# A change to a kernel

A Trainium2 kernel in raw Bass. Each change is traced through the code before it is run; then its result is given, and at the end why.

## The inputs

From the reference program:

~~~python
D_MODEL = 2048
BATCH = 1
SEQ = 512
DEPTH = 1
CHUNK = 64
HEAD_DIM = 64
SWA_Q_HEADS = D_MODEL // 128
SWA_KV_HEADS = SWA_Q_HEADS // 4
SWA_WINDOW = 128
SWA_WINDOW_CHUNKS = SWA_WINDOW // CHUNK
SB_HEADS = D_MODEL // 128
SB_BLOCK = 128
N_MEM = 256
X_HEADS = 4
X_HEAD_DIM = 128
FFN_HIDDEN = -(-8 * D_MODEL // 768) * 256
ROPE_THETA = 10000.0
NORM_EPS = 1e-6
NEG_INF = -1e30
SWA_Q_W = SWA_Q_HEADS * HEAD_DIM
SWA_KV_W = SWA_KV_HEADS * HEAD_DIM
SB_W = SB_HEADS * HEAD_DIM
IN_SPLITS = (SWA_Q_W, SWA_Q_W + SWA_KV_W, SWA_Q_W + 2 * SWA_KV_W,
             SWA_Q_W + 2 * SWA_KV_W + SB_W, SWA_Q_W + 2 * SWA_KV_W + 2 * SB_W)
IN_WIDTH = SWA_Q_W + 2 * SWA_KV_W + 3 * SB_W
kernel_name = "hybrid_swa_sink_stickbreaking_gated_block"
_drawn_inputs = setup_inputs
def setup_inputs(seed: int = 0) -> dict:
    key = jax.random.key(seed)
    ks = jax.random.split(key, 24)
    f32 = jnp.float32
    def w(k, shape, fan_in):
        return jax.random.normal(k, shape, f32) * (fan_in ** -0.5)
    def gain(k, shape):
        return 1.0 + 0.02 * jax.random.normal(k, shape, f32)
    x = jax.random.normal(ks[0], (BATCH, SEQ, D_MODEL), f32)
    mem = jax.random.normal(ks[1], (BATCH, N_MEM, D_MODEL), f32)
    offset = jax.random.randint(ks[2], (BATCH, 1), 0, 4096, dtype=jnp.int32)
    positions = (jnp.arange(SEQ, dtype=jnp.int32)[None, :] + offset).astype(jnp.int32)
    return {
        "x": x,
        "mem": mem,
        "positions": positions,
        "norm_mix_g": gain(ks[3], (DEPTH, D_MODEL)),
        "w_in": w(ks[4], (DEPTH, D_MODEL, IN_WIDTH), D_MODEL),
        "sinks": 0.5 * jax.random.normal(ks[5], (DEPTH, SWA_Q_HEADS), f32),
        "w_branch_a": w(ks[6], (DEPTH, SWA_Q_W, D_MODEL), SWA_Q_W),
        "w_branch_b": w(ks[7], (DEPTH, SB_W, D_MODEL), SB_W),
        "w_gate": w(ks[8], (DEPTH, D_MODEL, 2 * D_MODEL), D_MODEL),
        "b_gate": 0.02 * jax.random.normal(ks[9], (DEPTH, 2 * D_MODEL), f32),
        "w_out": w(ks[10], (DEPTH, D_MODEL, D_MODEL), D_MODEL),
        "norm_cross_g": gain(ks[11], (DEPTH, D_MODEL)),
        "norm_mem_g": gain(ks[12], (DEPTH, D_MODEL)),
        "w_xq": w(ks[13], (DEPTH, D_MODEL, X_HEADS * X_HEAD_DIM), D_MODEL),
        "w_xkv": w(ks[14], (DEPTH, D_MODEL, 2 * X_HEADS * X_HEAD_DIM), D_MODEL),
        "w_xo": w(ks[15], (DEPTH, X_HEADS * X_HEAD_DIM, D_MODEL), X_HEADS * X_HEAD_DIM),
        "norm_ffn_g": gain(ks[16], (DEPTH, D_MODEL)),
        "w_gu": w(ks[17], (DEPTH, D_MODEL, 2 * FFN_HIDDEN), D_MODEL),
        "w_down": w(ks[18], (DEPTH, FFN_HIDDEN, D_MODEL), FFN_HIDDEN),
        "final_norm_g": gain(ks[19], (D_MODEL,)),
    }
def setup_inputs(seed=0):
    import zlib
    import numpy as np
    out = dict(_drawn_inputs(seed))
    spreads = {}
    factors = {'norm_mix_g': 6.066,
     'sinks': 8.0,
     'b_gate': 8.0,
     'norm_cross_g': 8.0,
     'norm_mem_g': 8.0,
     'norm_ffn_g': 4.146,
     'final_norm_g': 2.915}
    for name, (base, spread) in spreads.items():
        noise = np.random.default_rng([zlib.crc32(name.encode()), seed]).standard_normal(out[name].shape)
        drawn = base * np.exp(spread * noise) if base else spread * noise
        out[name] = __import__('jax').numpy.asarray(drawn.astype(out[name].dtype))
    for name, factor in factors.items():
        out[name] = (out[name] * factor).astype(out[name].dtype)
    return out
~~~

## The kernel

This version passes the check below. Parts that the changes do not touch are left out, as marked.

~~~python
import numpy as np
from contextlib import ExitStack, contextmanager
import concourse.bass as bass
from concourse import mybir
P = 128
D = 2048
S = 512
KT = D // P
HD = 64
HALF = HD // 2
SWA_HEADS, SWA_KV = D // 128, D // 128 // 4
SWA_W, KV_W = SWA_HEADS * HD, SWA_KV * HD
# ... lines 13 to 38 left out
MIXES = (FFN // P - DIRECT) // 2
MIX_UNITS = 8
U_MIX = U_FFN + 4 * DIRECT
U_DOWN = U_MIX + MIX_UNITS * MIXES
# ... lines 43 to 69 left out
ROPED_FOR = tuple(max(ROPED.index(f"q{2 * d + 1}"), ROPED.index(f"k{2 * d // 4}")) + 1 for d in range(DUOS))
# ... lines 71 to 84 left out
READ_STEPS = 3
FREED_BY = {1: 1, 3: 2, 5: 3}
TOLD = (0, 2, 4)
INLINE = 10, 11
ORDER = [*INLINE, *(p for p in range(1, MIXES + 1) if p not in INLINE), 0]
UPS_STORED = [1 + sum(q not in INLINE for q in range(1, p + 1)) for p in range(MIXES + 1)]
# ... lines 91 to 93 left out
    def at(self, k=0):
# ... lines 95 to 111 left out
def block_kernel(nc, w, xT, xN, memT, params, rope_const, pos, out):
# ... lines 113 to 115 left out
    with ctx:
        def sb(name, shape, dt, stack=ctx):
            return stack.enter_context(nc.sbuf_tensor(name, shape, dt))
        def sem(name):
            return ctx.enter_context(nc.semaphore(name))
# ... lines 121 to 127 left out
        rstd = sb("rstd", [P, S], F32)
# ... lines 129 to 159 left out
        with ExitStack() as a:
            sb("place_of_t_hi", [P, KT, S], F32, a)
            cg = sb("cg", [P, 2, S], F32, a)
            cu = sb("cu", [P, 2, S], F32, a)
# ... lines 164 to 171 left out
            va = sb("va", [P, QT + SHIFTED, KV_W], F32, a)
            qa = sb("qa", [P, 8 * P], F32, a)
            pr = [sb(f"pr{n}", [P, 8, P], F32, a) for n in range(2)]
            stat_a = sb("stat_a", [P, 2, 6, 8], F32, a)
        mem_stat = sb("mem_stat", [P, NM], F32)
        qx = sb("qx", [P, XH, S], F32)
        with ExitStack() as a:
            mem = sb("mem", [P, KT, NM], F32, a)
        with ExitStack() as a:
            kx = sb("kx", [P, XH, NM], F32, a)
            vx = sb("vx", [P, 2, XH * XD], F32, a)
            s_x = sb("s_x", [P, 4, NM], F32, a)
            pt_x = sb("pt_x", [P, 2, S], F32, a)
        gt, sg = cg[:, 0, :], cu[:, 0, :]
        va_t = tuple(pr[0][:, 4 * n:4 * n + 4, :].rearrange("p a b -> p (a b)") for n in range(2))
        pos_t = qa[:, 0:S]
        gate_b, gate_a = (scaled, vt), (pos_t, rb)
        diag = sq_sum
        square_tmp = (gt, sg)
        acc = [ctx.enter_context(nc.psum_tensor(f"acc{n}", [P, S], F32)) for n in range(2)]
        both_ps = ctx.enter_context(nc.psum_tensor("ps", [P, 6 * S], F32))
        ps = [both_ps[:, 3 * S * n:3 * S * (n + 1)] for n in range(2)]
        raw_in = [sem(f"raw_in{n}") for n in range(RING)]
        hi_done, lo_done = sem("hi_done"), sem("lo_done")
        unit_done = sem("unit_done")
        half_done = sem("half_done")
        acc_free = sem("acc_free")
        par_in, pos_in, mem_in = sem("par_in"), sem("pos_in"), sem("mem_in")
        x_in = [sem(f"x_in{n}") for n in range(KT // X_TILES)]
        const_ready = sem("const_ready")
        x_tokens_in = [sem(f"x_tokens_in{t}") for t in range(QT)]
        token_squared, diag_ready, rstd_in = sem("token_squared"), sem("diag_ready"), sem("rstd_in")
        h_hi, h_lo = sem("h_hi"), sem("h_lo")
        mg_hi, mg_lo = sem("mg_hi"), sem("mg_lo")
        mem_hi, mem_lo = sem("mem_hi"), sem("mem_lo")
        cross_squared, cross_summed = sem("cross_squared"), sem("cross_summed")
        squared, squares_added = sem("squared"), sem("squares_added")
        sq_ready, sq_done = sem("sq_ready"), sem("sq_done")
        stat_done, std_ready, rstd_ready = sem("stat_done"), sem("std_ready"), sem("rstd_ready")
        z_done, a_turned, pv_done = sem("z_done"), sem("a_turned"), sem("pv_done")
        zb_ready, p_ready, sums_ready = sem("zb_ready"), sem("p_ready"), sem("sums_ready")
        soft_ready = sem("soft_ready")
        u_ready, a_ready, a_hi_done, a_lo_done = (sem(n) for n in ("u_ready", "a_ready", "a_hi_done", "a_lo_done"))
        o_hi_done = sem("o_hi_done")
        ps_free = sem("ps_free")
        qk_hi_done, qk_lo_done = sem("qk_hi_done"), sem("qk_lo_done")
        tr_done, v_hi_done, va_ready = sem("tr_done"), sem("v_hi_done"), sem("va_ready")
        sig_ready, mix_ready = sem("sig_ready"), sem("mix_ready")
        ang_ready, trig_ready = sem("ang_ready"), sem("trig_ready")
        rot_ready, qa_ready = sem("rot_ready"), sem("qa_ready")
        s_done, max_ready, exp_ready, prob_ready = (sem(n) for n in ("s_done", "max_ready", "exp_ready", "prob_ready"))
        ptr_done, pt_ready = sem("ptr_done"), sem("pt_ready")
        hid_hi, hid_lo = sem("hid_hi"), sem("hid_lo")
# ... lines 225 to 230 stand in the diff
        x_back = [sem(f"x_back{n}") for n in range(KT // X_TILES)]
        x_gained, t_made, t_hi_done, t_lo_done = (sem(n) for n in ("x_gained", "t_made", "t_hi_done", "t_lo_done"))
        sums_made = sem("sums_made")
        gated, hid_made, products_read = sem("gated"), sem("hid_made"), sem("products_read")
        products_done = sem("products_done")
        gate_t = nc.dram_tensor("gate_t", (FFN // P // 2, P, 2, S), F32).ap()
        up_t = nc.dram_tensor("up_t", (FFN // P // 2, P, 2, S), F32).ap()
        x_spill = nc.dram_tensor("x_spill", (P, KT, S), F32).ap()
        piece_done, gained = sem("piece_done"), sem("gained")
        out_ready, stored = sem("out_ready"), sem("stored")
        act_step, dve_step = sem("act_step"), sem("dve_step")
        def act_tile(k):
            return act_hi[:, k, :], act_lo[:, k, :]
        def hc_tile(k):
            return act_tile(k) if k < UK else (act2_hi[:, k - UK, :], act2_lo[:, k - UK, :])
        def o_tile(k):
            return o_hi[:, k, :], o_lo[:, k, :]
        def act2_tile(k):
            return act2_hi[:, k, :], act2_lo[:, k, :]
        mem_hi_v = act_hi[:, UK:KT, :].rearrange("p a (b n) -> p (a b) n", n=NM)
        mem_lo_v = act_lo[:, UK:KT, :].rearrange("p a (b n) -> p (a b) n", n=NM)
        def mem_tile(k):
            return mem_hi_v[:, k, :], mem_lo_v[:, k, :]
        def late_bank(i):
            n = i - FIRST_DONE
            return ps[0][:, S * n:S * (n + 1)] if n < 3 else ps[1][:, S * (n - 2):S * (n - 1)] if n < 5 else acc[n % 2] \
                if n < 7 else ps[0][:, 0:S]
        def f(ap):
            return ap.bitcast(F32)
        def blocks(ap):
# ... lines 261 to 266 stand in the diff
            return raw[:, 2 * (n % 4):2 * (n % 4) + 2, :].rearrange("p r (b c) -> p (r b) c", b=4)
        def mix_half(hi, n):
            if n % 3 == 0:
                return (wm_hi if hi else wm_lo)[:]
            ring = (w_hi if hi else w_lo)[:].rearrange("p r (b c) -> p (r b) c", b=4)
            return ring[:, 7 * (n % 3 - 1):7 * (n % 3), :]
        def hid_part(slot, b):
            return slice(UK + GROUP * slot + b, UK + GROUP * slot + b + 2)
        def sig_tmp(b):
            return (cg, cu)[b // 2][:]
        def bank(n, i):
            if i == 0:
                return acc[n][:]
            return both_ps[:, S * (i - 1):S * i]
        def two_banks(t, h):
            return both_ps[:, 2 * S * t:2 * S * (t + 1)].rearrange("p (a s) -> p a s", a=2)[:, :, SH * h:SH * (h + 1)]
        def swa_rows(d, hf, n):
            rows, bank = slice(HD * n, HD * n + HD), slice(S * n, S * (n + 1))
            return (rows, slice(2 * d, 2 * d + 2), slice(2 * P * hf, 2 * P * (hf + 1))), (rows, bank)
        block = ctx.enter_context(nc.Block())
        @block.sync
        def _(sp):
            def weights(n):
                if n >= RING:
                    sp.wait_ge(lo_done, n - RING + 1)
                sp.dma_start(raw[:, n % RING, :], w[n, :, :]).then_inc(raw_in[n % RING], 16)
            def features(c):
                part = slice(X_TILES * c, X_TILES * (c + 1))
                sp.dma_start(x[:, part, :], xT[:, part, :]).then_inc(x_in[c], 16)
            def tokens(t):
                sp.dma_start(x_tokens[:, t, :], xN[:, t, :]).then_inc(x_tokens_in[t], 16)
            weights(0)
            features(0)
            weights(1)
            weights(2)
            for c in range(1, 4):
                features(c)
            tokens(0)
            tokens(1)
            weights(3)
            features(4)
            features(5)
            tokens(2)
            features(6)
            features(7)
            weights(4)
            tokens(3)
            for n in range(RING + 1, 2 * RING):
                weights(n)
            def ring(first, end):
                with sp.Fori(first, end) as i:
                    for s in range(RING):
                        sp.wait_ge(lo_done, i * RING + (s - RING + 1))
                        sp.dma_start(raw[:, s, :], w[i * RING + s, :, :]).then_inc(raw_in[s], 16)
# ... lines 321 to 344 left out
            for n in range(MIX_UNITS * MIXES):
                if n == 2:
                    sp.wait_ge(unit_done, U_MIX - 1)
                elif n != 3:
# ... lines 349 to 351 left out
            def hidden_in(g, parts=range(0, GROUP, 2)):
                for b in parts:
# ... lines 354 to 356 left out
                    if g:
                        sp.wait_ge(up_stored, 16 * UPS_STORED[p])
# ... lines 359 to 375 left out
            for n in range(5, UNITS - U_DOWN):
                late_weights(n)
                if n < 8:
                    x_in_again(n)
                g, at = divmod(n - 5, KT // 2)
                if at == 0 and g and g + 1 < GROUPS:
                    sp.wait_ge(unit_done, U_DOWN + KT // 2 * g)
                    hidden_in(g + 1)
            for n, (h, first, end) in enumerate(SCALED):
                tiles_, cols = slice(first, end), slice(SH * h, SH * (h + 1))
                sp.wait_ge(out_ready, n + 1)
                sp.dma_start(out[tiles_, :, cols].rearrange("m p s -> p m s"), x[:, tiles_, cols]).then_inc(stored, 16)
            sp.wait_ge(stored, 16 * len(SCALED))
        @block.gpsimd
        def _(pool):
            step = Tally()
            def link(ins):
                ins.then_inc(sq_ready, 1)
                step.add()
                pool.wait_ge(sq_ready, step.at())
            link(nc.gpsimd.memset(ident[:], 0.0))
            link(nc.gpsimd.affine_select(out=ident[:], in_=ident[:], compare_op=ALU.not_equal, fill=1.0,
                                         base=0, pattern=[[-1, P]], channel_multiplier=1))
            nc.gpsimd.memset(ones[:], 1.0).then_inc(const_ready, 1)
            nc.gpsimd.memset(eps_t[:], EPS).then_inc(const_ready, 1)
            link(nc.gpsimd.memset(sb_mask[:], 0.0))
            for j in range(QT):
                d = sb_mask[:, SB_OFF[j]:SB_OFF[j] + P]
                last = nc.gpsimd.affine_select(out=d, in_=d, compare_op=ALU.is_gt, fill=NEG, base=0,
                                               pattern=[[1, P]], channel_multiplier=-1)
            last.then_inc(const_ready, 1)
            def squares(tile, tmp, total):
                link(nc.gpsimd.tensor_tensor(tmp, tile, tile, ALU.mult))
                link(nc.gpsimd.tensor_tensor(total, total, tmp, ALU.add))
            pool.wait_ge(mem_in, 16)
            link(nc.gpsimd.memset(mem_stat[:], 0.0))
            with repeat(pool, KT, [(step, 2)]) as m:
                squares(mem[:, m, :], rstd[:, 0:NM], mem_stat[:])
            nc.gpsimd.tensor_copy(mem_stat[:, 0:1], mem_stat[:, 0:1]).then_inc(sq_done, 1)
            pool.wait_ge(acc_free, A_OUT + KT + 1)
            link(nc.gpsimd.memset(sq_sum[:], 0.0))
            with repeat(pool, KT, [(step, 2)]) as m:
                pool.wait_ge(acc_free, m + (A_OUT + KT + 1))
                squares(x[:, m, :], rstd[:], sq_sum[:])
            nc.gpsimd.tensor_copy(sq_sum[:, 0:1], sq_sum[:, 0:1]).then_inc(sq_done, 1)
            pool.wait_ge(acc_free, A_XO + 1)
            link(nc.gpsimd.memset(sq_sum[:], 0.0))
            for m in range(KT):
                pool.wait_ge(cross_squared, m + 1)
                nc.gpsimd.tensor_tensor(sq_sum[:], sq_sum[:], square_tmp[m % 2], ALU.add)\
                    .then_inc(cross_summed, 1)
                pool.wait_ge(cross_summed, m + 1)
            for n in range(MIX_UNITS * MIXES):
                part = mix_raw(n)
                pool.wait_ge(mix_in[n % 4], 16 * (n // 4 + 1))
                link(nc.gpsimd.tensor_tensor(part[:, 4, :], part[:, 0, :], part[:, 1, :], ALU.subtract))
# ... lines 432 to 437 stand in the diff
                    hidden = over_lo[:, tiles_, :]
                    pool.wait_ge(sig_made, len(INLINE) + 2 * (g - 1) + b // 2 + 1)
                    link(nc.gpsimd.tensor_tensor(hidden, hidden, sig_tmp(b), ALU.mult))
                    pool.wait_ge(up_scaled, 2 * (g - 1) + b // 2 + 1)
                    nc.gpsimd.tensor_tensor(hidden, hidden, over_hi[:, tiles_, :], ALU.mult).then_inc(hid_mixed, 1)
        @block.scalar
        def _(act):
            act.dma_start(par[:], params).then_inc(par_in, 16)
            hd, step, pair, out_no, tr = Tally(), Tally(), Tally(), Tally(), Tally()
            def link(ins):
                ins.then_inc(act_step, 1)
                step.add()
                act.wait_ge(act_step, step.at())
            converted = Tally()
            def convert(ahead=RING - 1):
                s = converted.n % RING
                loop = [(i, st // RING) for i, st in converted.loops]
                turn = converted.n // RING + 1 - (MIX_UNITS * MIXES // RING if converted.n >= U_DOWN else 0)
                for i, st in loop:
                    turn = i * st + turn
                act.wait_ge(raw_in[s], turn * 16)
                if converted.loops or converted.n >= RING:
                    act.wait_ge(unit_done, converted.at(-ahead))
                nc.scalar.activation(w_hi[:, s, :], raw[:, s, :], ACT.Copy).then_inc(hi_done, 1)
                converted.add()
            def units(n=1):
                for _ in range(n):
                    convert()
            def token_square(t):
                act.wait_ge(x_tokens_in[t], 16)
                nc.scalar.activation(x_tokens[:, t, :], x_tokens[:, t, :], ACT.Square,
                                     accum_out=token_stat[:, 0, t:t + 1]).then_inc(token_squared, 1)
            nc.scalar.preload_act_table_set("sqrt_and_others")
            convert()
            act.wait_ge(par_in, 16)
            for m in range(KT):
                if m % X_TILES == 0:
                    act.wait_ge(x_in[m // X_TILES], 16)
                nc.scalar.activation(act_hi[:, m, :], x[:, m, :], ACT.Copy,
                                     scale=par[:, G_MIX + m:G_MIX + m + 1]).then_inc(h_hi, 1)
                if m == X_TILES - 1:
                    units(2)
                if m == UK - 1:
                    token_square(0)
                    token_square(1)
                    units()
                if m == UK + 3:
                    token_square(2)
            units()
            token_square(3)
            act.wait_ge(token_squared, QT)
            act.wait_ge(const_ready, 3)
            nc.scalar.activation(token_stat[:, 1, :], token_stat[:, 0, :], ACT.Sqrt, bias=eps_t[:, 0:1],
# ... lines 491 to 544 left out
            nc.scalar.activation(rstd[:], ps[0][:, 0:S], ACT.Copy).then_inc(rstd_in, 1)
# ... lines 546 to 686 left out
            std(2, ps[0], rstd, S)
# ... lines 688 to 743 left out
                    act.wait_ge(sums_made, i + 1)
                    act.wait_ge(unit_done, converted.n - 2)
                    nc.scalar.activation(mix_half(True, i), mix_raw(i)[:, 1:8, :], ACT.Copy).then_inc(hi_done, 1)
                    converted.add()
            def store_gate(p):
                act.dma_start(gate_t[p, :, :, :], cg[:]).then_inc(gate_stored, 16)
            def store_up(p):
                act.dma_start(up_t[p, :, :, :], cu[:]).then_inc(up_stored, 16)
            def direct_copy(dst):
                act.wait_ge(unit_done, U_FFN + 2 * (out_no.n - A_FFN + 1))
                out_no.add()
                nc.scalar.activation(dst, acc[(out_no.n - 1) % 2][:], ACT.Copy).then_inc(acc_free, 1)
            def hidden_high(slot, b):
                part = hid_part(slot, b)
                act.wait_ge(hid_mixed, mixed_no.at(1))
                mixed_no.add()
                nc.scalar.activation(act_hi[:, part, :], over_lo[:, part, :], ACT.Copy).then_inc(hid_hi, 1)
            def sigmoid_high(slot, b):
                if b == 0:
                    act.wait_ge(gate_stored, 16 * (MIXES + 1))
                else:
                    act.wait_ge(up_stored, 16 * UPS_STORED[MIXES])
                act.wait_ge(gate_scaled, sig_no.at(1))
                nc.scalar.activation(sig_tmp(b), over_lo[:, hid_part(slot, b), :], ACT.Sigmoid).then_inc(sig_made, 1)
                sig_no.add()
            mixed_no, sig_no = Tally(), Tally(len(INLINE))
            units()
            act.wait_ge(h_lo, 3 * KT)
            act.wait_ge(x_spilled[0], 64)
            x_gain([*range(4), *range(UK, UK + 4)])
            act.wait_ge(x_spilled[1], 64)
            x_gain([*range(4, UK), *range(UK + 4, KT)])
            act.wait_ge(cross_summed, KT)
            direct_copy(cg[:, 0, :])
            units()
            std(4, ps[0], rstd, S)
            nc.scalar.preload_act_table_set("sigmoid_and_others")
            mixed_high(0)
            units()
            mixed_high(1)
            units()
            direct_copy(cu[:, 0, :])
            units()
            mix_convert()
            direct_copy(cg[:, 1, :])
            mix_convert()
            direct_copy(cu[:, 1, :])
            act.wait_ge(acc_free, A_DOWN)
            store_gate(0)
            store_up(0)
            mix_convert(3)
            for p in range(1, MIXES + 1):
                inline, last = p in INLINE, p == MIXES
# ... lines 797 to 802 stand in the diff
                    act.wait_ge(products_read, READ_STEPS * (2 * p - 1))
                    store_gate(p)
                if last:
                    mix_convert()
                    for b in range(0, GROUP, 2):
                        if b:
                            convert(1)
                        act.wait_ge(hid_in_first[b // 2], 16)
                        nc.scalar.activation(act_hi[:, hid_part(0, b), :], over_lo[:, hid_part(0, b), :], ACT.Copy)\
                            .then_inc(hid_hi, 1)
                    convert(1)
                    convert(2)
                else:
                    mix_convert(4)
                if inline:
                    act.wait_ge(hid_made, INLINE.index(p) + 1)
                    store_gate(p)
                else:
                    act.wait_ge(products_read, READ_STEPS * 2 * p)
                    store_up(p)
                if not last:
                    mix_convert(1 if inline else 2)
            def group(slot):
                units(3)
                sigmoid_high(slot, 0)
                units()
                hidden_high(slot, 0)
                units()
                sigmoid_high(slot, 2)
                units()
                hidden_high(slot, 2)
                units(2)
            def final_piece(i):
                read_out()
                if 2 < i < ALL_DONE:
                    act.wait_ge(squares_added, i - 2 - (i > FIRST_DONE))
                m, cols = PIECES[i]
                dst = square_tmp[i % 2] if i else sq_sum
                nc.scalar.activation(dst[:, cols], x[:, m, cols], ACT.Square).then_inc(squared, 1)
                act.wait_ge(squared, i + 1)
                nc.scalar.activation(x[:, m, cols], x[:, m, cols], ACT.Copy,
                                     scale=par[:, G_FINAL + m:G_FINAL + m + 1]).then_inc(gained, 1)
            def final_std(h):
                cols = slice(SH * h, SH * (h + 1))
                act.wait_ge(stat_done, 5 + h)
                nc.scalar.activation(rstd[:, cols], ps[1][:, cols], ACT.Sqrt, bias=eps_t[:, 0:1],
                                     scale=1.0 / D).then_inc(std_ready, 1)
            with repeat(act, (GROUPS - 1) // 2, [(converted, KT), (mixed_no, 4), (sig_no, 4)]):
                group(1)
                group(0)
            out_no.add(KT * (GROUPS - 1))
            nc.scalar.preload_act_table_set("sqrt_and_others")
            for i in range(ALL_DONE):
# ... lines 856 to 863 left out
        def _(dve):
            hd, step, pair, out_no, tr, sig = Tally(), Tally(), Tally(), Tally(), Tally(), Tally()
            converted, swa, hid = Tally(), Tally(), Tally()
            def link(ins):
                ins.then_inc(dve_step, 1)
                step.add()
                dve.wait_ge(dve_step, step.at())
# ... lines 871 to 886 left out
            def scale_out(dst, k=2):
                unit.add(k)
                dve.wait_ge(unit_done, unit.at())
                nc.vector.tensor_tensor(dst, output()[:], rstd[:], ALU.mult).then_inc(acc_free, 1)
# ... lines 891 to 896 left out
            def x_low(dst, hi, m, gain):
                dve.wait_ge(h_hi, h.at(1))
                nc.vector.scalar_tensor_tensor(dst, x[:, m, :], par[:, bass.ds(m + gain, 1)], f(hi),
                                               ALU.mult, ALU.subtract).then_inc(h_lo, 1)
# ... lines 901 to 911 left out
            for t in range(QT):
                last = nc.vector.tensor_scalar(diag[:, P * t:P * (t + 1)], ident[:], token_stat[:, 2, t:t + 1], None,
                                               ALU.mult)
            last.then_inc(diag_ready, 1)
            units(2)
            def z_out(n):
                dve.wait_ge(z_done, hd.at(1 + n))
                nc.vector.scalar_tensor_tensor(zb[n][:], ps[n][:, 0:SB_COLS], HD ** -0.5, sb_mask[:],
                                               ALU.mult, ALU.add).then_inc(zb_ready, 1)
# ... lines 921 to 924 left out
            def running_sum(n):
                dve.wait_ge(p_ready, hd.at(1 + n))
                for at, length in zip(SB_OFF, SB_LEN):
                    cols = slice(at, at + length)
                    last = nc.vector.tensor_tensor_scan(pf[n][:, cols], ones[:, 0:1].broadcast_to([P, length]),
                                                        pf[n][:, cols], 0.0, ALU.mult, ALU.add)
# ... lines 931 to 996 left out
            nc.vector.tensor_tensor(scaled[:], ps[1][:, 0:S], rstd[:], ALU.mult).then_inc(acc_free, 1)
# ... lines 998 to 1011 left out
            def gates(gate_tiles, first_pass):
                def branches(m, last=False):
                    for b in range(2):
# ... lines 1015 to 1023 left out
                        nc.vector.tensor_tensor(dst if first_pass else g, output()[:], g, ALU.mult)\
# ... lines 1025 to 1055 left out
            link(nc.vector.tensor_scalar(sin_t[:], sin_t[:], rc[:, 0:1], None, ALU.mult))
            link(nc.vector.tensor_scalar(pos_t, sin_t[:], 1 / (2 * np.pi), None, ALU.mult))
            link(nc.vector.tensor_scalar(pos_t, pos_t, ROUND, None, ALU.add))
            link(nc.vector.tensor_scalar(pos_t, pos_t, -ROUND, None, ALU.add))
            for c in TWO_PI:
                link(nc.vector.scalar_tensor_tensor(sin_t[:], pos_t, -c, sin_t[:], ALU.mult, ALU.add))
            link(nc.vector.tensor_scalar(cos_t[:], sin_t[:], np.pi / 2, None, ALU.add))
            link(nc.vector.tensor_scalar(pos_t, cos_t[:], np.pi, -2 * np.pi, ALU.is_gt, ALU.mult))
# ... lines 1064 to 1066 left out
            def rope(r):
# ... lines 1068 to 1078 left out
                link(nc.vector.tensor_tensor(dst, chunks(output()), chunks(cos_t), ALU.mult))
                nc.vector.tensor_tensor(rb[:], rb[:], sin_t[:], ALU.mult).then_inc(acc_free, 1)
# ... lines 1081 to 1086 left out
            def swa_max(d, hf):
# ... lines 1088 to 1093 left out
                for n in range(2):
                    sink = SINK + 2 * d + n
                    last = nc.vector.tensor_scalar(st[:, 0, 4 * n:4 * n + 4], st[:, 0, 4 * n:4 * n + 4],
                                                   HD ** -0.5, par[:, sink:sink + 1], ALU.mult, ALU.max)
                link(last)
                link(nc.vector.tensor_scalar(st[:, 1, :], st[:, 0, :], -1.0, None, ALU.mult))
# ... lines 1100 to 1104 left out
            def swa_prob(d, hf):
# ... lines 1106 to 1109 left out
                nc.vector.tensor_tensor(pr[hf][:], ps[hf][:, 0:2 * S].rearrange("p (b k) -> p b k", b=8),
                                        st[:, 5, :].unsqueeze(2).broadcast_to([P, 8, P]), ALU.mult)\
# ... lines 1112 to 1126 left out
            link(nc.vector.scalar_tensor_tensor(sin_t[:], sin_t[:], rc[:, 1:2], rstd[:], ALU.mult, ALU.mult))
            link(nc.vector.tensor_tensor(cos_t[:], cos_t[:], rstd[:], ALU.mult))
# ... lines 1129 to 1187 left out
            def mem_low(first, n):
                for m in range(first, first + n):
                    dve.wait_ge(mem_hi, m + 1)
                    nc.vector.scalar_tensor_tensor(mem_lo_v[:, m, :], mem[:, m, :], par[:, G_MEM + m:G_MEM + m + 1],
                                                   f(mem_hi_v[:, m, :]), ALU.mult, ALU.subtract).then_inc(mem_lo, 1)
# ... lines 1193 to 1196 left out
            rstd_of(2, rstd, S)
            scale_out(qx[:, 0, :])
            units(2)
            def kv_out(dst):
                unit.add(2)
                dve.wait_ge(unit_done, unit.at())
                nc.vector.tensor_tensor(dst, output()[:, 0:NM], mem_stat[:], ALU.mult).then_inc(acc_free, 1)
# ... lines 1204 to 1211 left out
            def x_max(n):
# ... lines 1213 to 1215 left out
                nc.vector.tensor_scalar(stat_x[:, 1, :], stat_x[:, 0, :], -XD ** -0.5, None, ALU.mult)\
                    .then_inc(max_ready, 1)
            def x_prob(n):
                dve.wait_ge(exp_ready, swa.at(1))
                link(nc.vector.reciprocal(stat_x[:, 0, :], stat_x[:, 2, :]))
                nc.vector.tensor_tensor(s_x[:], s_x[:], stat_x[:, 0, :].unsqueeze(2).broadcast_to([P, 4, NM]),
                                        ALU.mult).then_inc(prob_ready, 1)
# ... lines 1223 to 1261 left out
                    unit.add()
                else:
                    units()
            x_low(act_lo[:, KT - 1, :], act_hi[:, KT - 1, :], KT - 1, G_FFN)
            half = Tally(KT // 2)
            def mixed_sums(c):
                b11, b12, b21, b22 = (x[:, UK * k + 4 * c:UK * k + 4 * c + 4, SH * t:SH * (t + 1)]
                                      for k in range(2) for t in range(2))
                dve.wait_ge(x_gained, UK * (c + 1))
                link(nc.vector.tensor_tensor(b22, b12, b22, ALU.subtract))
                link(nc.vector.tensor_tensor(b12, b12, b11, ALU.subtract))
                link(nc.vector.tensor_tensor(b11, b11, b22, ALU.subtract))
                nc.vector.tensor_tensor(b21, b21, b11, ALU.subtract).then_inc(t_made, 1)
            def mixed_low(c):
                for n, m in enumerate((4 * c, 4 * c + 2, UK + 4 * c, UK + 4 * c + 2)):
                    dve.wait_ge(t_hi_done, 4 * c + n + 1)
                    nc.vector.tensor_tensor(t_lo[:, m:m + 2, :], x[:, m:m + 2, :], f(t_hi[:, m:m + 2, :]),
                                            ALU.subtract).then_inc(t_lo_done, 1)
            def mix_low(n=1):
                for _ in range(n):
                    i = converted.n - U_MIX
                    dve.wait_ge(hi_done, converted.n + 1)
                    nc.vector.tensor_tensor(mix_half(False, i), mix_raw(i)[:, 1:8, :], f(mix_half(True, i)),
                                            ALU.subtract).then_inc(lo_done, 1)
                    converted.add()
            def hidden_low(slot, b):
                part = hid_part(slot, b)
                dve.wait_ge(hid_hi, hid.at(1))
                nc.vector.tensor_tensor(act_lo[:, part, :], over_lo[:, part, :], f(act_hi[:, part, :]), ALU.subtract)\
                    .then_inc(hid_lo, 1)
                hid.add()
            def read_products(g, dst, between=lambda: None):
                n = g % 2
                out = blocks(dst[:])
                def freed(ins):
                    ins.then_inc(products_read, 1)
                    read.add()
                    dve.wait_ge(products_read, read.n)
                def half(i, h):
                    return bank(n, i)[:, SH * h:SH * (h + 1)]
                def added(to, base, product, told=link):
                    link(nc.vector.tensor_tensor(to, product(1), base, ALU.add))
                    told(nc.vector.tensor_tensor(to, product(0), to, ALU.add))
                both_tiles = [P, 2, SH]
                dve.wait_ge(products_done, len(TOLD) * g + 1)
                link(nc.vector.tensor_copy(out[:, 1, :], half(0, 1)))
                link(nc.vector.tensor_tensor(out[:, 1, :], half(0, 0), out[:, 1, :], ALU.add))
                dve.wait_ge(products_done, len(TOLD) * g + 2)
                added(out[:, 0:4:3, :], out[:, 1:2, :].broadcast_to(both_tiles), lambda h: two_banks(0, h), freed)
                dve.wait_ge(products_done, len(TOLD) * g + 3)
                added(out[:, 1:3, :], out[:, 3:4, :].broadcast_to(both_tiles), lambda h: two_banks(1, h))
                added(out[:, 3, :], out[:, 2, :], lambda h: half(3, h), freed)
                between()
# ... lines 1315 to 1321 stand in the diff
                    if i > 1:
                        dve.wait_ge(squares_added, i - 1 - (i >= FIRST_DONE))
                    cols = PIECES[i][1]
                    nc.vector.tensor_tensor(sq_sum[:, cols], sq_sum[:, cols], square_tmp[i % 2][:, cols], ALU.add)\
                        .then_inc(squares_added, 1)
            def add_piece(i):
                m, cols = PIECES[i]
                dve.wait_ge(piece_done, i - WHOLE + 1)
                src = output() if i < FIRST_DONE else late_bank(i)
                if i >= FIRST_DONE:
                    out_no.add()
                nc.vector.tensor_tensor(x[:, m, cols], x[:, m, cols], src[:, 0:SH], ALU.add).then_inc(acc_free, 1)
                add_final_square(i - 1)
            def final_rstd(h):
                cols = slice(SH * h, SH * (h + 1))
                dve.wait_ge(std_ready, 5 + h)
                nc.vector.reciprocal(rstd[:, cols], rstd[:, cols]).then_inc(rstd_ready, 1)
                dve.wait_ge(rstd_ready, 5 + h)
            def final_scale(n):
                h, first, end = SCALED[n]
                tiles_, cols = slice(first, end), slice(SH * h, SH * (h + 1))
                last = max(i for i, (m, part) in enumerate(PIECES) if first <= m < end
                           and part in (slice(0, S), cols))
                dve.wait_ge(gained, last + 1)
                nc.vector.tensor_tensor(x[:, tiles_, cols], x[:, tiles_, cols],
                                        rstd[:, cols].unsqueeze(1).broadcast_to([P, end - first, SH]), ALU.mult)\
                    .then_inc(out_ready, 1)
            def first_addition():
                units()
                dve.wait_ge(x_back[0], 16)
                dve.wait_ge(half_done, half.at(1))
                add_out(0)
            def down(m, last=False, first=False, between=lambda: None):
                if not (first and m == 0):
                    units()
                if first:
                    dve.wait_ge(x_back[m // X_TILES], 16)
                if not (first and m == 0):
                    dve.wait_ge(half_done, half.at(1))
                    add_out(m)
                if last:
                    add_final_square(m - 1)
                between()
                dve.wait_ge(unit_done, unit.at(1))
                add_out(m + 1)
                if last:
                    add_final_square(m)
                unit.add()
                half.add()
                if first and m == 0:
                    units()
            units()
            mixed_sums(0)
            units()
            mixed_sums(1)
            units()
            mixed_low(0)
            units()
            mixed_low(1)
            units()
            unit.add(4 * DIRECT)
            out_no.add(2 * DIRECT)
            mix_low()
            rstd_of(4, rstd, S)
            mix_low(4)
            for p in range(1, MIXES + 1):
                inline, last = p in INLINE, p == MIXES
# ... lines 1389 to 1402 stand in the diff
                    hidden_low(0, 2)
# ... lines 1404 to 1416 stand in the diff
                def times_rstd(over_, b, told):
                    tiles_ = over_[:, hid_part(slot, b), :]
                    nc.vector.tensor_tensor(tiles_, tiles_, both, ALU.mult).then_inc(told, 1)
                def next_group(n):
                    if n == 1:
                        dve.wait_ge(hid_in[slot], arrived[slot].at(64))
                        arrived[slot].add(64)
                    if n in (1, 3):
                        times_rstd(over_lo, n - 1, gate_scaled)
                    elif n in (2, 4):
                        times_rstd(over_hi, n - 2, up_scaled)
                    elif n in (5, 6):
                        hidden_low(slot, 2 * (n - 5))
                for n in range(KT // 2):
                    down(2 * n, first=first, between=units if first and n == 0 else lambda: next_group(n))
            arrived = Tally(), Tally()
            per_group = [(converted, KT), (unit, KT), (out_no, 2 * KT), (half, KT), (hid, GROUP), (arrived[0], 64),
                         (arrived[1], 64)]
            middle(1, True)
            middle(0)
            with repeat(dve, (GROUPS - 3) // 2, per_group):
                middle(1)
                middle(0)
            for n in range(WHOLE // 2):
                down(2 * n, last=True)
            for i in range(WHOLE, FIRST_DONE + 1):
                if i == WHOLE + 2:
                    units()
                add_piece(i)
            final_rstd(0)
            for i in range(FIRST_DONE + 1, ALL_DONE):
                add_piece(i)
                if i in (FIRST_DONE + 2, FIRST_DONE + 4):
                    final_scale((i - FIRST_DONE) // 2 - 1)
            assert out_no.n == A_LAST and unit.n == UNITS - SPLIT and converted.n == UNITS
            final_scale(2)
            final_rstd(1)
            for n in range(3, len(SCALED)):
                final_scale(n)
        @block.tensor
        def _(pe):
            u, out_no, hd, tr, swa = Tally(), Tally(), Tally(), Tally(), Tally()
            half, hid = Tally(), Tally()
            def output():
                a = acc[out_no.n % 2]
                if out_no.loops or out_no.n >= 2:
                    pe.wait_ge(acc_free, out_no.at(-1))
                out_no.add()
                return a
            def unit(dst, tiles, start, stop, arrive=None):
                s = u.n % RING
                pe.wait_ge(lo_done, u.at(1))
                for k, (ah, al) in enumerate(tiles):
                    if arrive:
# ... lines 1471 to 1477 left out
            def two_outputs(tile=act2_tile, banks=None):
# ... lines 1479 to 1482 left out
                for n, k in order:
                    if k == 0:
                        dst[n] = output()[:]
                        if banks:
                            pe.wait_ge(products_read, banks[n])
# ... lines 1488 to 1782 left out
            def mix_unit(g, c):
# ... lines 1784 to 1786 left out
                for at, (w_block, kind, (ks, toks)) in enumerate(PRODUCTS):
                    dst = bank(g % 2, at)
                    if c == 0 and g and at in FREED_BY:
                        pe.wait_ge(products_read, READ_STEPS * (g - 1) + FREED_BY[at])
# ... lines 1791 to 1821 left out
            def pieces():
                for i in range(WHOLE, ALL_DONE):
                    m, cols = PIECES[i]
                    n, b = divmod(m - WHOLE, 2)
# ... lines 1826 to 1853 left out
            down(0, split.at(), banks=(READ_STEPS * (2 * MIXES - 2) + 1, READ_STEPS * (2 * MIXES - 1) + 1))
# ... lines 1855 to 1910 left out
def kernel(x, mem, positions, norm_mix_g, w_in, sinks, w_branch_a, w_branch_b, w_gate, b_gate, w_out,
# ... lines 1912 to 1924 left out
    arrays = {
# ... lines 1926 to 1931 left out
        "pos": np.broadcast_to(a["positions"].astype(np.int32)[:, ::-1], (P, S)),
# ... lines 1933 to 1940 left out
~~~

## The check

Each version is built for the chip and then run in the instruction-level simulator with its race detector on. The run must end, and the outputs must be finite and agree with the reference within bounds. A version can fail by a data race, a semaphore race, a deadlock, NaN or inf, wrong values, a read of memory that it has not written, or a refusal by the build. The simulator fills memory that was never written with NaN and refuses most reads of bytes that still belong to an earlier tile.

## Change 1, to the kernel above

~~~diff
--- before.py
+++ after.py
@@ -225,6 +225,7 @@
         gate_stored, up_stored = sem("gate_stored"), sem("up_stored")
         mix_in = [sem(f"mix_in{n}") for n in range(4)]
         gate_scaled, up_scaled, sig_made, hid_mixed = (sem(n) for n in ("gate_scaled", "up_scaled", "sig_made", "hid_mixed"))
+        sig_used = sem("sig_used")
         hid_in_first = [sem(f"hid_in_first{n}") for n in range(2)]
         hid_in = [sem(f"hid_in{n}") for n in range(2)]
         x_spilled = [sem(f"x_spilled{n}") for n in range(2)]
@@ -261,6 +262,7 @@
             return ap.rearrange("p a (h s) -> p (a h) s", h=2)
         def hid_tile(slot, k):
             return act_tile(UK + GROUP * slot + k)
+        both = rstd[:].unsqueeze(1).broadcast_to([P, 2, S])
         def mix_raw(n):
             if n % 4 >= 2:
                 return (over_lo, over_hi)[n % 4 - 2][:, 0:UK, SH:S]
@@ -432,6 +434,21 @@
                 link(nc.gpsimd.tensor_tensor(part[:, 5:7, :], part[:, 0:5:4, :],
                                              part[:, 3:4, :].broadcast_to([P, 2, 2 * P]), ALU.add))
                 nc.gpsimd.tensor_tensor(part[:, 7, :], part[:, 2, :], part[:, 6, :], ALU.subtract).then_inc(sums_made, 1)
+                p, at = divmod(n - 7, MIX_UNITS)
+                if p + 1 in INLINE:
+                    k = INLINE.index(p + 1)
+                    if at == 0:
+                        pool.wait_ge(products_read, READ_STEPS * (2 * p + 1))
+                        nc.gpsimd.tensor_tensor(cg[:], cg[:], both, ALU.mult).then_inc(gate_scaled, 1)
+                    if at == 1:
+                        pool.wait_ge(sig_made, k + 1)
+                        nc.gpsimd.tensor_tensor(cg[:], cg[:], cu[:], ALU.mult).then_inc(sig_used, 1)
+                    if at == 2:
+                        pool.wait_ge(sig_used, k + 1)
+                        link(nc.gpsimd.tensor_tensor(cg[:], cg[:], both, ALU.mult))
+                    if at == 4:
+                        pool.wait_ge(products_read, READ_STEPS * (2 * p + 2))
+                        nc.gpsimd.tensor_tensor(cg[:], cg[:], cu[:], ALU.mult).then_inc(hid_made, 1)
             for g in range(1, GROUPS):
                 for b in range(0, GROUP, 2):
                     tiles_ = hid_part(g % 2, b)
@@ -797,6 +814,7 @@
                 mix_convert(2)
                 if inline:
                     mix_convert()
+                    act.wait_ge(up_stored, 16 * UPS_STORED[p - 1])
                     act.wait_ge(gate_scaled, INLINE.index(p) + 1)
                     nc.scalar.activation(cu[:], cg[:], ACT.Sigmoid).then_inc(sig_made, 1)
                 else:
@@ -1315,7 +1333,6 @@
                 dve.wait_ge(unit_done, U_MIX + 4 * (g + 1))
                 added(out[:, 1:3, :], out[:, 1:3, :], lambda h: two_banks(2, h), freed)
             read = Tally()
-            both = rstd[:].unsqueeze(1).broadcast_to([P, 2, S])
             def add_final_square(i):
                 if 1 <= i < ALL_DONE - 1 and i != FIRST_DONE - 1:
                     dve.wait_ge(squared, i + 1)
@@ -1389,14 +1406,7 @@
                 dve.wait_ge(gate_stored, 16 * p)
                 read_products(2 * p - 2, cg)
                 mix_low(2)
-                if inline:
-                    mix_low()
-                    dve.wait_ge(up_stored, 16 * UPS_STORED[p - 1])
-                    nc.vector.tensor_tensor(cg[:], cg[:], both, ALU.mult).then_inc(gate_scaled, 1)
-                    dve.wait_ge(sig_made, INLINE.index(p) + 1)
-                    link(nc.vector.tensor_tensor(cg[:], cg[:], cu[:], ALU.mult))
-                else:
-                    mix_low()
+                mix_low()
                 if last:
                     hidden_low(0, 0)
                     units()
@@ -1404,13 +1414,10 @@
                 else:
                     mix_low()
                 dve.wait_ge(up_stored, 16 * UPS_STORED[p - 1])
+                if inline:
+                    dve.wait_ge(sig_used, INLINE.index(p) + 1)
                 read_products(2 * p - 1, cu, first_addition if last else lambda: None)
-                if inline:
-                    mix_low(3)
-                    link(nc.vector.tensor_tensor(cg[:], cg[:], cu[:], ALU.mult))
-                    nc.vector.tensor_tensor(cg[:], cg[:], both, ALU.mult).then_inc(hid_made, 1)
-                    mix_low()
-                elif not last:
+                if not last:
                     mix_low(4)
             unit.add(MIX_UNITS * MIXES)
             def middle(slot, first=False):
~~~

### Trace

1. The diff, in order.
- A new semaphore `sig_used`.
- `both`, the broadcast of `rstd`, moves from the Vector block to the outer scope.
- The Pool mix loop gains four guarded steps on `cg`, `cu` and `both`. They use `products_read`, `sig_made`, `sig_used`, `gate_scaled` and `hid_made`.
- ScalarE gains an `up_stored` wait before the inline sigmoid.
- VectorE loses its inline multiplies and the waits beside them. It gains a `sig_used` wait before the second `read_products` and now runs plain `mix_low` calls.

2. Constants. FFN_HIDDEN is 5632, so FFN // P is 44. The two gate and two up `direct_copy` calls match `2 * DIRECT` outputs, so DIRECT is 2 and MIXES is 21. The Pool loop runs n = 0..167. For n = 0..6, `divmod(n - 7, 8)` gives p = -1, and `p + 1 = 0` is not in INLINE. For iteration 10, p = 9 and n = 79..86; for 11, p = 10 and n = 87..94. The last inline action is at n = 91, inside the loop. Neither inline iteration is the last one (21).

3. Do the Pool thresholds name the right reads? `read_products` increments `products_read` three times per call, so call g ends at 3(g+1). In iteration 10 the calls are g = 18 into `cg` and g = 19 into `cu`. Pool waits for 3·19 = 57 at n = 79 and 3·20 = 60 at n = 83. In iteration 11 they are 63 and 66, for g = 20 and 21. The third increment is on the final `added(out[:, 1:3, :], ..., freed)`, after linked writes, so the whole tile is written. These thresholds agree.

4. Could Pool's waits starve the conversion chain? Before iteration 10, ScalarE and VectorE have each done 5 + 8·9 = 77 mix units (0..76).
- Call g = 18 needs `unit_done` U_MIX + 76, units 0..75, whose lows exist.
- VectorE then does `mix_low(2)`, units 77 and 78. ScalarE has converted those and converts 79. `sums_made` 80 is incremented at n = 79 before Pool waits for 57.
- Converting 79 needs 77 completed units, hence PE unit 76, the start of g = 19. Its bank waits need at most `products_read` 57, which call 18 supplies.
- Pool scales `cg` and gives `gate_scaled` 1. ScalarE, past `up_stored`, writes the sigmoid and `sig_made` 1.

5. The middle of the iteration. Pool at n = 80 makes the sums first, then waits for `sig_made` 1 and gives `sig_used` 1. ScalarE converts 80 after the sigmoid; VectorE's fourth low of this iteration is unit 80, reached before it waits for `sig_used` 1. Pool never needs low 80 to reach that increment: n = 80 reuses the raw slot of unit 76, already lowered. n = 81, 82 and 83 reuse the slots of 77, 78 and 79, all lowered before the new VectorE wait. The SP wait in lines 349 to 351 is left out; a slot's reuse needs at most these lows.

6. The end of the iteration. Call 19 needs units up to 79, lowered. ScalarE's conversions 80..83 need at most 81 completed units, hence PE unit 80, the first of g = 20. That needs low 80 and `products_read` 58 to 60, all from call 19. Pool at n = 83 makes sum 84 before waiting for 60, so conversion 83 is not held. Pool then gives `hid_made` 1; ScalarE stores the gate and converts 84. VectorE's new `mix_low(4)` covers 81..84, and its unit 84 waits on ScalarE, which waits on `hid_made`, which needs only `products_read` 60, already given. No cycle exists. Iteration 11 repeats this with every unit raised by 8.

7. `cg` hazards. Call 18 overwrites it after `gate_stored` 160, stores 0..9. Pool's scale follows 57; the sigmoid's read follows `gate_scaled`; Pool's next overwrite follows `sig_made`. The Trainium skill's GPSIMD Engine Reference says consecutive Pool instructions are no barrier between its cores. The pairs here are covered: scale to product through `gate_scaled` then `sig_made`, product to second scale by `pool.wait_ge(sig_used, k + 1)`, second scale to the last product by `link`. The store follows `hid_made`, and call 20 waits for `gate_stored` 176, store 10 included.

8. `cu` hazards. `UPS_STORED[9]` is 1 + 9 = 10, so the sigmoid's overwrite follows stores 0..9, and with them the VectorE writes of call 17. Should call 19 overwrite the sigmoid while Pool reads it? `dve.wait_ge(sig_used, INLINE.index(p) + 1)` stops that. Pool's read of the up product precedes `hid_made` 1, which ScalarE waits for before iteration 11's sigmoid. `UPS_STORED[10]` is again 10, correctly, as inline ups are not stored. After iteration 11, call 23 writes `cu`: VectorE has waited for `gate_stored` 192, which follows `hid_made` 2 and so Pool's last read.

9. Shared semaphores. Pool now makes the first two `gate_scaled` increments and VectorE's `times_rstd` the later ones. Can they mix? Pool's second leads to `sig_made` 2, `sig_used` 2 and VectorE's wait in iteration 11, before any VectorE increment. ScalarE's `sig_no` starts at 2, so its later waits ask for 3 onward. `sig_used` and `hid_made` each have one incrementing engine. `link` still keeps `sq_ready` equal to `step`, all on Pool. `sig_made` waits for the groups still start at `len(INLINE) + 1`.

10. `rstd` on Pool. It is final after VectorE's `rstd_of(4, rstd, S)`, before the first mix call. That helper's body is left out, but `products_read` 57 comes much later on VectorE, and the removed multiplies read the same final value. The next overwrite is `final_std`, behind `hid_made` on ScalarE.

11. Arithmetic and legality. The old result is scaled gate × sigmoid × up × rstd; the new one moves the second rstd before up, changing only rounding. All new Pool operands are fp32 SBUF tiles of [P, 2, S]; `cg`, `cu` and `rstd` are not PSUM, which the skill page "PSUM — Partial Sum Buffer" forbids to GpSimd. `both` is defined before the blocks and still visible to `times_rstd`. One more semaphore joins a printed list below the 256 on the core, of which some are reserved.

12. Weighing. The riskiest new access is call 19's overwrite of `cu` while Pool may read the sigmoid; the `sig_used` wait on VectorE closes it. The riskiest wait, Pool's `products_read` 60 at n = 83, comes after the sums ScalarE needs. Nothing printed leads to a failure, so the forecast is a pass, with the remaining doubt in the left-out SP wait and `rstd_of`.

Verdict before the run: it passes the check (chance of passing: 90 in 100).

### Result

The version passed the check.

## Why change 1 passed

A near version failed with a data race:

~~~text
RaceCondition: Single-core race (core 0)
WRITE(cu) without proper synchronization with prior op READ(cu) that updates up_stored to 160, but this WRITE only waited on up_stored >= 144. The prior op is SDMA packets on HWDGE queue of Activation (qActDynamicHW) engines 0,1,2,3,4,5,6,7,8,9,10,11,12,13,14,15 (#22 on engine 0).
Prior Instruction I-3969 : ACT DMACopy wait:S[products_read]>=54 out=[dt.float32@up_t_set+1179648:[[1024, 128], [1, 1024]]] in=[dt.float32@cu_set:[[1024, 128], [1, 1024]]] queue=qActDynamicHW mode=Copy oob_is_err=True cce_op=AluOpType.bypass single_packet=False ant_dge_precooked=True  update:S[up_stored]+=16
[cut]
~~~

From that version to this one:

~~~diff
--- before.py
+++ after.py
@@ -815,4 +815,5 @@
                 if inline:
                     mix_convert()
+                    act.wait_ge(up_stored, 16 * UPS_STORED[p - 1])
                     act.wait_ge(gate_scaled, INLINE.index(p) + 1)
                     nc.scalar.activation(cu[:], cg[:], ACT.Sigmoid).then_inc(sig_made, 1)
~~~

The delicate write is the inline sigmoid, `nc.scalar.activation(cu[:], cg[:], ACT.Sigmoid)`. At p = 10 it overwrites `cu`, from which the DMA of `store_up(9)` reads. ScalarE issued that DMA, but issue does not complete it; the skill's DMA page says that the ordering a kernel author has is the completion semaphore.

In the passing kernel VectorE waited for `16 * UPS_STORED[p - 1]` and then gave `gate_scaled`, so the sigmoid inherited the wait. The change moves that increment to Pool, whose `products_read` threshold 57 carries only VectorE's wait from p = 9, 16·9 = 144. VectorE's remaining p = 10 wait comes after call 18, and `gate_scaled` does not depend on it. The new `act.wait_ge(up_stored, 16 * UPS_STORED[p - 1])` restores 16·10 = 160 on the writer itself.

The near version lacks exactly that line. Its message names the reader: `I-3969`, with `S[products_read]>=54` = 3·2·9, the store at p = 9, updating `up_stored` to 160 against a wait of 144. The printed part of the message does not name the writer, but the one added line is a wait for 160 directly on the path to the p = 10 sigmoid, and with it the race is gone; call 19, the other write of `cu` at p = 10, already waited for 160. So the writer is that sigmoid. The deciding rule, that an engine's write must follow the completion of the DMA reading those bytes, comes from the message and agrees with the DMA page.

On a chip. No chip run of this version is shown, and a pass in the simulator leaves that open.

The trace in hindsight. The forecast was right. Step 8 decided it: `UPS_STORED[9]` is 10, so the sigmoid waits for stores 0..9. Recounted: call 18 needs units 0..75, call 19 units 0..79, Pool waits for 57 and 60 and then 63 and 66, and `gate_stored` reaches 176 before call 20.

Step 12 ranked call 19's overwrite of `cu` as the riskiest access, while the near run broke on the protection of the sigmoid's write, which step 8 had closed. Steps 5 and 10 leaned on the left-out SP wait and `rstd_of`; the pass settles both doubts for the simulator only.

To carry over. When a computation moves to another engine, list every wait that stood before its semaphore increment, and check that each later writer which inherited those waits still has them, above all for a buffer that a DMA is still reading.
